# A change to a kernel

A Trainium2 kernel in raw Bass. Each change is traced through the code before it is run; then its result is given, and at the end why.

## The inputs

From the reference program:

~~~python
D_MODEL = 1024
BATCH = 1
SEQ = 256
DEPTH = 2
CHUNK = 64
N_MEM = 256
EPS = 1e-6
MASK_VALUE = -1e30
D_MIX = D_MODEL
HG_HEADS = 4
HG_DIM = D_MIX // 4 // HG_HEADS
D_A = HG_HEADS * HG_DIM
D_B = D_MIX // 4
CONV_W = 3
CONV_GROUPS = 4
D_C = D_MIX - D_A - D_B
MLA_HEADS = 8
MLA_V = D_C // MLA_HEADS
MLA_NOPE = 64
MLA_ROPE = 32
Q_LORA = D_MODEL // 4
KV_LORA = D_MODEL // 8
ROPE_THETA = 10000.0
Q_BLOCK = 128
SPLIT_SIZES = (D_A, D_A, D_A, D_A, D_B, D_B, D_B, Q_LORA, KV_LORA, MLA_ROPE)
D_IN = 4 * D_A + 3 * D_B + Q_LORA + KV_LORA + MLA_ROPE
XA_HEADS = 4
XA_DIM = D_MODEL // XA_HEADS
N_GROUPS = 4
EXPERTS_PER_GROUP = 8
N_EXPERTS = N_GROUPS * EXPERTS_PER_GROUP
TOP_K = 2
D_EXPERT = D_MODEL // 4
kernel_name = 'hybrid_chunk_causal_block'
~~~

The reference program's inputs, by name, type and shape:

~~~text
x: float32 [1, 256, 1024]
mem: float32 [1, 256, 1024]
positions: int32 [1, 256]
norm_mix: float32 [2, 1024]
w_in: float32 [2, 1024, 2208]
hgrn_lower_bounds: float32 [2, 256]
hgrn_norm: float32 [2, 64]
conv_w: float32 [2, 3, 256]
conv_norm: float32 [2, 256]
mla_q_norm: float32 [2, 256]
mla_w_uq: float32 [2, 256, 768]
mla_kv_norm: float32 [2, 128]
mla_w_ukv: float32 [2, 128, 1024]
mla_out_norm: float32 [2, 512]
w_out: float32 [2, 1024, 1024]
norm_cross: float32 [2, 1024]
norm_mem: float32 [2, 1024]
xa_wq: float32 [2, 1024, 1024]
xa_wk: float32 [2, 1024, 1024]
xa_wv: float32 [2, 1024, 1024]
xa_wo: float32 [2, 1024, 1024]
norm_ffn: float32 [2, 1024]
router_group_w: float32 [2, 1024, 4]
router_group_b: float32 [2, 4]
router_expert_w: float32 [2, 4, 1024, 8]
router_expert_b: float32 [2, 4, 8]
expert_w_gate: float32 [2, 32, 1024, 256]
expert_w_up: float32 [2, 32, 1024, 256]
expert_w_down: float32 [2, 32, 256, 1024]
final_norm: float32 [1024]
~~~

## The kernel

This version passes the check below. Parts that the changes do not touch are left out, as marked.

~~~python
from contextlib import ExitStack
import numpy as np
import concourse.bass as bass
from concourse import mybir
F32 = mybir.dt.float32
I32 = mybir.dt.int32
U8 = mybir.dt.uint8
ALU = mybir.AluOpType
ACT = mybir.ActivationFunctionType
AX = mybir.AxisListType
P = 128
L = 2
S = 256
D = 1024
T = S // P
KC = D // P
# ... lines 17 to 20 left out
MH, NOPE, ROPE, MV = 8, 64, 32, 64
# ... lines 22 to 26 left out
NE = NG * EG
FE = 256
SLOTS = 32
QUAD = 4
RING = 6
UNIT = 4096
LEVELS = 5
UNIT_DMAS = 1
LOADED = 16 * UNIT_DMAS
# ... lines 36 to 46 left out
UNIT_NUMBER = {unit[0]: n for n, unit in enumerate(UNITS)}
KEYS_VALUES = [unit[0] for unit in UNITS[:8]]
FIRST_KEYS_VALUES = KEYS_VALUES[:7]
OTHERS = [unit[0] for unit in UNITS[8:]]
# ... lines 51 to 55 left out
UNIT_AT = [0]
for _n in range(len(UNITS)):
    UNIT_AT.append(UNIT_AT[-1] + P * unit_width(_n))
QUADS_PER_STEP = 1
UNITS_PER_QUAD = 6
STEP_UNITS = QUADS_PER_STEP * UNITS_PER_QUAD
DRAIN = 6
EARLY = 6
EARLY_QUAD = 1
EARLY_ORDER = ((0, 1, 3, 2, 4), (0, 1, 5, 3, 2, 4))
assert STEP_UNITS % RING == 0
MOE_STEPS = NE // QUAD // QUADS_PER_STEP
EXPERT_UNITS = NE // QUAD * UNITS_PER_QUAD
QUADS = MOE_STEPS * QUADS_PER_STEP
NEXT_IN_QUAD, NEXT_BEHIND_LAYER = {2: "xk0", 3: "xk1", 4: "xk2", 5: "xk3", 6: "xv0", 7: "xv1"}, ["xv2"]
def units_in_use_order(lay):
    out = []
    for q in range(QUADS):
        ups = {QUADS - 1: 3, DRAIN - 1: 6}.get(q, 4)
        out += [(lay, q * UNITS_PER_QUAD + n) for n in range(ups)]
        if lay == 0 and q in NEXT_IN_QUAD:
            out.append((1, NEXT_IN_QUAD[q]))
        out += [(lay, q * UNITS_PER_QUAD + n) for n in range(ups, 6)]
    return out
def place_units(lay):
    buffers, last_in_ring, last_in_early = {}, [-1] * RING, []
    first_early = (EARLY_QUAD + 1) * UNITS_PER_QUAD - len(EARLY_ORDER[lay])
    for at, unit in enumerate(units_in_use_order(lay)):
        k = unit[1]
        if unit[0] == lay and first_early <= k < (EARLY_QUAD + 1) * UNITS_PER_QUAD:
            buffer = EARLY_ORDER[lay][k - first_early]
        elif unit[0] == lay and last_in_early and last_in_early[0][0] <= last_in_ring[0]:
            buffer = last_in_early.pop(0)[1]
        else:
            buffers[unit] = None
            last_in_ring = last_in_ring[1:] + [at]
            continue
        buffers[unit] = buffer
        if buffer in LOADED_AGAIN[lay]:
            last_in_early.append((at, buffer))
    return buffers
LOADED_AGAIN = ((0, 1, 3, 4), (0, 1, 2, 3, 4, 5))
PLACED = [place_units(lay) for lay in range(L)]
EARLY_USES = [(lay, k, PLACED[lay][lay, k]) for lay in range(L) for k in range(EXPERT_UNITS) if PLACED[lay][lay, k] is not None]
LAST_IN_QUADS = NEXT_IN_QUAD[QUADS - 1]
def early_buffer(lay, k):
    return PLACED[lay][lay, k]
def early_use(lay, k):
    return next(n for n, use in enumerate(EARLY_USES) if use[:2] == (lay, k))
def early_loads(lay, k):
    n = early_use(lay, k)
    by_halves = [use[2] == 4 and use[1] < (EARLY_QUAD + 1) * UNITS_PER_QUAD for use in EARLY_USES]
    return sum(1 + by_halves[m] for m in range(n + 1) if EARLY_USES[m][2] == EARLY_USES[n][2])
def early_freed_by(lay, k):
    n = early_use(lay, k)
    return max(m for m in range(n) if EARLY_USES[m][2] == EARLY_USES[n][2]) + 1
def units_of_quads(lay, quads):
    return [unit for unit in units_in_use_order(lay) if unit[0] == lay and unit[1] // UNITS_PER_QUAD in quads or unit[0] != lay
            and next(q for q in NEXT_IN_QUAD if NEXT_IN_QUAD[q] == unit[1]) in quads]
def expert_ring_units(lay, quads):
    return [unit for unit in units_of_quads(lay, quads) if PLACED[lay][unit] is None]
RING_ORDER, LATER_ROUNDS_AT = [(0, name) for name in FIRST_KEYS_VALUES + OTHERS], []
for _lay in range(L):
    RING_ORDER += expert_ring_units(_lay, range(DRAIN))
    LATER_ROUNDS_AT.append(len(RING_ORDER))
    RING_ORDER += expert_ring_units(_lay, range(DRAIN, QUADS))
    if _lay == 0:
        RING_ORDER += [(1, name) for name in NEXT_BEHIND_LAYER + OTHERS]
RING_AT = {unit: n for n, unit in enumerate(RING_ORDER)}
# ... lines 125 to 138 left out
def shape_tables():
# ... lines 140 to 152 left out
    half = ROPE // 2
    freq = np.float32(10000.0) ** (-np.arange(half, dtype=np.float32) * np.float32(2.0) / np.float32(ROPE))
    put("invfreq", freq[i % half][:, None])
    sine = i // ROPE % 2 == 1
    put("sinsign", np.where(sine & (i % ROPE < half), -1.0, 1.0)[:, None])
# ... lines 158 to 167 left out
    return t, m.reshape(P, LEVELS * P)
# ... lines 169 to 197 left out
def hybrid_trunk(nc, tables, level_masks, a, out):
    with ExitStack() as ctx:
        def sb(name, shape, dt=F32, stack=ctx):
            return stack.enter_context(nc.sbuf_tensor(name, shape, dt))
        def sem(name):
            return ctx.enter_context(nc.semaphore(name))
        ring = [sb(f"ring{n}", [P, UNIT]) for n in range(RING)]
        early = [None] * EARLY
        early[4] = sb("early4", [P, UNIT])
        early[5] = sb("early5", [P, UNIT])
        h = early[4][:, 0:T * D].rearrange("p (t d) -> p t d", t=T)
        qT = early[4][:, T * D:UNIT].rearrange("p (c s) -> p c s", c=KC)
# ... lines 210 to 237 left out
        with ExitStack() as st:
            for n in (2, 3, 1, 0):
                early[n] = sb(f"early{n}", [P, UNIT], F32, st)
# ... lines 241 to 244 left out
        EARLY_REST = 2 * UNIT
# ... lines 246 to 277 left out
        with ExitStack() as st:
# ... lines 279 to 281 left out
            yy = sb("yy", [P, D], F32, st)
            sel = sb("sel", [P, T, QUAD, SLOTS], F32, st)
            comb = sb("comb", [P, T, QUAD, SLOTS], F32, st)
            hid = sb("hid", [P, FE], F32, st)
            turned = states.rearrange("p a b s -> p (a b) s")
            rt = turned.rearrange("p c s -> p (c s)")
# ... lines 288 to 294 left out
        bank = [ctx.enter_context(nc.psum_tensor(f"bank{n}", [P, 512], F32)) for n in range(8)]
        def sums(t, n):
            return bank[4 + 2 * t + n]
# ... lines 298 to 307 left out
        of_experts = ["rounds", "sel_written", "comb_written", "m_gather", "m_up", "m_turn", "m_down", "m_scatter",
                      "xt_ready", "silu", "hid_ready", "turned", "ya_ready", "yv_ready"]
        EXPERTS = [{n: sem(f"{n}{lay}") for n in of_experts} for lay in range(L)]
        LATER_ROUNDS = [{n: sem(f"later_{n}{lay}") for n in of_experts + ["places_moved"]} for lay in range(L)]
        h_moved = sem("h_moved")
        h_back = sem("h_back")
        next_gained = sem("next_gained")
        unit_in = [sem(f"unit_in{n}") for n in range(RING)]
# ... lines 316 to 321 stand in the diff
        x_in = sem("x_in")
        xT_in = sem("xT_in")
        tables_in = sem("tables_in")
        params_in = sem("params_in")
        masks_in = sem("masks_in")
        positions_in = sem("positions_in")
        mem_sumsq = sem("mem_sumsq")
# ... lines 329 to 352 left out
        def _(sp):
            issued = sp.alloc_register("issued")
            sp.reg_mov(issued, 0)
            sp.sem_inc(sp_took, 1)
            def expert_unit(lay, k, dst):
                return dst[:, :], expert_units[bass.ds(lay * EXPERT_UNITS + k, 1)].rearrange("u p x -> p (u x)")
            def load_early(lay, n):
                behind = len(EARLY_ORDER[lay]) - EARLY_ORDER[lay].index(n)
                dst, src = expert_unit(lay, (EARLY_QUAD + 1) * UNITS_PER_QUAD - behind, early[n])
                sp.dma_start(dst, src).then_inc(early_in[n], 16)
            def load_half_early(lay, n, half):
                behind = len(EARLY_ORDER[lay]) - EARLY_ORDER[lay].index(n)
                dst, src = expert_unit(lay, (EARLY_QUAD + 1) * UNITS_PER_QUAD - behind, early[n])
                x = slice(half * UNIT // 2, (half + 1) * UNIT // 2)
                sp.dma_start(dst[:, x], src[:, x]).then_inc(early_in[n], 16)
            def static_unit(base, n):
# ... lines 369 to 371 left out
                if before == "xout0":
                    sp.wait_ge(pe_job, INDEX[of, "xo3"] + 1)
                    load_early(of, 2)
                if before == 0:
                    load_half_early(of, 4, 1)
                    sp.wait_ge(M["normed"], in_layer(of, "normed", 6))
                    sp.wait_ge(h_moved, 2 * T * (of + 1))
                    load_half_early(of, 4, 0)
                sp.wait_ge(unit_free, base + (n + 1))
# ... lines 381 to 387 left out
                if isinstance(name, int):
                    dst, src = expert_unit(lay, name, ring[slot])
                else:
                    k = UNIT_NUMBER[name]
                    dst = ring[slot][:, 0:unit_width(k)]
                    src = fixed_units[lay:lay + 1, UNIT_AT[k]:UNIT_AT[k + 1]].rearrange("l (p x) -> p (l x)", p=P)
                sp.dma_start(dst, src).then_inc(unit_in[slot], 16)
            def load_again(lay, k):
# ... lines 396 to 402 stand in the diff
                        static_unit(base, RING_AT[unit])
                    elif unit[1] >= (EARLY_QUAD + 1) * UNITS_PER_QUAD:
                        load_again(lay, unit[1])
            def step_units(base, lay, j):
                for u in range(STEP_UNITS):
                    slot = (LATER_ROUNDS_AT[lay] + u) % RING
                    sp.wait_ge(unit_free, base + (LATER_ROUNDS_AT[lay] + u + 1))
                    dst, src = expert_unit(lay, j * STEP_UNITS + u, ring[slot])
                    sp.dma_start(dst, src).then_inc(unit_in[slot], 16)
            sp.wait_ge(unit_free, 1)
            first = fixed_units[0, UNIT_AT[0]:UNIT_AT[1]].rearrange("(p h x) -> p h x", p=P, h=2)
            for n in range(2):
                half = slice(n * KC // 2 * S, (n + 1) * KC // 2 * S)
                sp.dma_start(memN.rearrange("p c s -> p (c s)")[:, half], a["mem_turned"][:, half]).then_inc(memT_in[n], 16)
                sp.dma_start(ring[0][:, half], first[:, n]).then_inc(first_half_in if n == 0 else unit_in[0], 16)
            static_unit(0, 1)
            sp.dma_start(kT.rearrange("p c s -> p (c s)").rearrange("p (t d) -> p t d", t=T),
                         a["mem"].rearrange("b (t p) d -> p (b t) d", p=P)).then_inc(mem_in, 16)
            sp.dma_start(tab[:, :], tables[:, :]).then_inc(tables_in, 16)
            sp.dma_start(h[:, :, :], a["x"].rearrange("b (t p) d -> p (b t) d", p=P)).then_inc(x_in, 16)
            static_unit(0, 2)
            sp.dma_start(uT.rearrange("p c s -> p (c s)"), a["x_turned"][:, :]).then_inc(xT_in, 16)
            for lay in range(L):
                base = 0 if lay == 0 else sp.snap(issued)
                if lay:
                    quads_units(base, lay - 1, range(DRAIN, QUADS))
# ... lines 429 to 431 left out
                sp.wait_ge(sp_rounds, lay + 1)
                r = sp.value_load(rounds_i[0:1, 0:1], min_val=1, max_val=8)
                sp.sem_inc(sp_took, 1)
                with sp.If(r > 1):
                    with sp.Fori(1, r):
                        with sp.Fori(0, MOE_STEPS) as j2:
                            base_j = sp.snap(issued)
                            step_units(base_j, lay, j2)
                            sp.reg_add(issued, issued, STEP_UNITS)
            base = sp.snap(issued)
            quads_units(base, L - 1, range(DRAIN, QUADS))
            rows_out = out.rearrange("b (t p) d -> p (b t) d", p=P)
            for t in range(T):
                sp.wait_ge(first_scaled, t + 1)
                sp.dma_start(rows_out[:, t, 0:D // 2], result[:, t, 0:D // 2]).then_inc(stored, 16)
                sp.wait_ge(second_scaled, t + 1)
                sp.dma_start(rows_out[:, t, D // 2:D], result[:, t, D // 2:D]).then_inc(stored, 16)
            sp.wait_ge(stored, 16 * 2 * T)
        @block.tensor
        def _(pe):
            ring_base = pe.alloc_register("ring_base")
            pe.reg_mov(ring_base, 0)
            pe.sem_inc(unit_free, RING)
# ... lines 455 to 458 left out
            def begin(name, of=None):
# ... lines 460 to 464 left out
                return bank[JOBS[n][3]]
            def opened(name):
                return bank[JOBS[INDEX[lay, name]][3]]
            def after(name):
                wait_emptied(lay, name)
            def wait_number(base, n):
                pe.wait_ge(unit_in[n % RING], base + LOADED * (n // RING + 1))
            def wait_unit(base, name, of=None):
                wait_number(base, RING_AT[lay if of is None else of, name])
            def transposes(prefix, src, t, halves=(0, 1)):
                pe.wait_ge(M["normed"], in_layer(lay, "normed", {"mix": 0, "cross": 2}[prefix] + t + 1))
                for n in halves:
                    o = begin(f"{prefix}_xt{2 * t + n}")
                    for c in range(4):
                        mm = pe.transpose(o[:, c * P:c * P + P], src[:, t, 4 * n + c], ident)
# ... lines 480 to 491 left out
            def level(lv):
                pe.wait_ge(M["levels_ready"], in_layer(lay, "levels_ready", lv + 1))
                halves = [begin(f"lv{lv}e"), begin(f"lv{lv}o")]
                for t in range(T):
                    for pair in range(2):
                        x = (t * 2 + pair) * P
                        for odd in range(2):
                            lo = CHUNK * odd
                            mm = pe.matmul(halves[odd][:, x:x + P], kl[lo:lo + HD, pair, t * P:t * P + P],
# ... lines 501 to 542 left out
            def free_unit(name, of=None):
                pe.wait_ge(pe_job, INDEX[lay if of is None else of, name] + 1)
                pe.sem_inc(unit_free, 1)
            def unit_memory(base, n, buffer, loads):
                if buffer is None:
                    wait_number(base, n)
                    return ring[n % RING]
                pe.wait_ge(early_in[buffer], LOADED * loads)
                return early[buffer]
            def freed(buffer):
                return unit_free if buffer is None else early_free
            def gather(E, q):
                pe.wait_ge(E["sel_written"], q + 1)
                for half in range(2):
                    for c in range(4):
                        for t in range(T):
                            mm = pe.matmul(bank[half][:, c * P:c * P + P], hn[:, t, half * 4 + c],
                                           sel[:, t].rearrange("p e s -> p (e s)"), start=(t == 0), stop=(t == T - 1))
                    mm.then_inc(E["m_gather"], 1)
            def gather_tile(t, half):
                for c in range(4):
                    mm = pe.matmul(bank[half][:, c * P:c * P + P], hn[:, t, half * 4 + c], sel[:, t].rearrange("p e s -> p (e s)"),
                                   start=(t == 0 and c == 0), stop=(t == T - 1), skip_group_check=(c > 0))
                return mm
            def up(E, q, base, units, free_before, part=range(4)):
                for n in part:
                    number, buffer, loads = units[n]
                    if n % 2 == 0:
                        pe.wait_ge(E["xt_ready"], q * 2 + (n // 2 + 1))
                    w = unit_memory(base, number, buffer, loads).rearrange("p (w e c f) -> p e w c f", e=QUAD, w=2, c=2)
                    for c in range(2):
                        for e in range(QUAD):
                            mm = pe.matmul(bank[2][32 * e:32 * e + 32, :], xT[:, 2 * n + c, 32 * e:32 * e + 32],
                                           w[:, e, :, c], start=(n == 0 and c == 0), stop=(n == 3 and c == 1), tile_position=(0, 32 * e))
                        if n == 0 and c == 0 and free_before is not None:
                            pe.wait_ge(E["m_down"], q * 2)
                            pe.sem_inc(free_before, 1)
                    if n == 3:
                        mm.then_inc(E["m_up"], 1)
                    else:
                        mm.then_inc(freed(buffer), 1)
            def turn(E, q, odd, free_up, behind_job=None):
                pe.wait_ge(E["hid_ready"], q + 1)
                if behind_job is not None:
                    free_unit(behind_job, 1)
                pe.sem_inc(free_up, 1)
                of_hid, of_comb = bank[2][:, 256 - 256 * odd:512 - 256 * odd], bank[2][:, 256 * odd:256 * odd + 256]
                for c in range(2):
                    pe.transpose(of_hid[:, c * P:c * P + P], hid[:, c * P:c * P + P], ident)
                pe.wait_ge(E["comb_written"], q + 1)
# ... lines 593 to 605 stand in the diff
                                           start=(c == 0), stop=(c == 1), tile_position=(0, 32 * e))
                        if n == 0 and c == 0 and behind_job is not None:
                            free_unit(behind_job, 1)
                        if n == 1 and c == 0:
                            pe.wait_ge(E["m_down"], q * 2 + 1)
                            pe.sem_inc(freed(units[0][1]), 1)
                    mm.then_inc(E["m_down"], 1)
            def add_rows(E, q, odd, t, n, last=False):
# ... lines 614 to 619 stand in the diff
            def last_down_and_scatter(E, base, units):
                q = QUADS - 1
# ... lines 622 to 630 stand in the diff
            def spread_rstd(n, diagonals):
                pe.matmul(bank[7][:, n * S:(n + 1) * S], tb("ones"), diagonals, start=True, stop=True).then_inc(rows_turned, 1)
            lay = 0
            o = begin("xk0")
            w = slot_view("xk0")
            for k in range(2):
                for c in range(KC):
                    if k == 0 and c % 2 == 0:
                        pe.wait_ge(mem_gained, c // 2 + 1)
                    if k == 0 and c == 0:
                        pe.wait_ge(first_half_in, LOADED)
# ... lines 642 to 662 left out
            for lay in range(L):
                E = EXPERTS[lay]
# ... lines 665 to 716 left out
                for c in range(KC):
                    rows = slice(2 * ROPE * (c % 2), 2 * ROPE * (c % 2) + 2 * ROPE)
                    mm = pe.matmul(o[rows, 0:S], w[:, c, P:P + 2 * ROPE], uT[:, c], start=(c < 2), stop=(c >= KC - 2),
                                   tile_position=(0, 2 * ROPE * (c % 2)))
# ... lines 721 to 736 left out
                for pair in range(2):
                    for t in range(T):
                        for odd in range(2):
                            hx = (2 * pair + odd) * HD
                            mm = pe.matmul(o[64 * odd:64 * odd + 64, pair * S + t * P:pair * S + t * P + P],
                                           ih[:, t, hx:hx + HD], sacc[:, odd, t, pair], start=True, stop=True)
# ... lines 743 to 826 left out
                for n in range(2):
                    o = begin(f"mo{n}")
                    for t in range(T):
                        for k in range(4):
                            hx = 4 * n + k
                            dst = o[64 * (k % 2):64 * (k % 2) + 64, (k // 2) * S + t * P:(k // 2) * S + (t + 1) * P]
                            for kt in range(t + 1):
                                mm = pe.matmul(dst, mV[:, kt, hx * MV:(hx + 1) * MV], mpt1[:, kt, hx] if t else mpt0[:, hx],
# ... lines 835 to 877 left out
                def outputs(t):
                    after(f"xt{2 * t + 1}")
                    for n in range(2):
                        o = begin(f"xo{2 * t + n}")
                        for k in range(4):
                            ch = 4 * n + k
                            for kt in range(T):
                                mm = pe.matmul(o[:, k * P:(k + 1) * P], vv[:, kt, ch * P:(ch + 1) * P], pT[:, kt, ch // 2, t * P:t * P + P],
                                               start=(k == 0 and kt == 0), stop=(kt == 1), skip_group_check=(k > 0))
# ... lines 887 to 950 left out
                for half in range(2):
                    gather_tile(1, half).then_inc(E["m_gather"], 1)
                def units_of(q, first, behind):
                    ks = [q * UNITS_PER_QUAD + n for n in range(first, behind)]
                    return [(RING_AT.get((lay, k)), early_buffer(lay, k), 0 if early_buffer(lay, k) is None else early_loads(lay, k)) for k in ks]
                def later_rounds(S, r):
                    with pe.If(r > 1):
                        with pe.Fori(MOE_STEPS, r * MOE_STEPS) as step:
                            base_j = pe.snap(ring_base)
                            pe.reg_add(ring_base, ring_base, LOADED * STEP_UNITS // RING)
                            for g in range(QUADS_PER_STEP):
                                q = step * QUADS_PER_STEP + (g - QUADS)
                                at = LATER_ROUNDS_AT[lay] + g * UNITS_PER_QUAD
# ... lines 964 to 966 left out
                                down(S, q, base_j, [(at + n, None, 0) for n in range(4, 6)])
                                pe.wait_ge(S["m_down"], q * 2 + 2)
                                pe.sem_inc(unit_free, 1)
                                for t in range(T):
                                    scatter(S, q, g % 2, t)
                for q in range(QUADS - 1):
                    up(E, q, base, units_of(q, 0, 4), freed(units_of(q - 1, 5, 6)[0][1]) if q and q != DRAIN else None)
# ... lines 974 to 981 left out
                    turn(E, q, q % 2, freed(units_of(q, 3, 4)[0][1]))
# ... lines 983 to 993 left out
                    down(E, q, base, units_of(q, 4, 6), name if q + 1 != DRAIN else None, q + 1 != DRAIN)
                    if q + 1 == DRAIN:
                        for t in range(T):
                            scatter(E, q, q % 2, t)
                        pe.wait_ge(E["m_down"], q * 2 + 2)
                        pe.sem_inc(freed(units_of(q, 5, 6)[0][1]), 1)
# ... lines 1000 to 1006 left out
                q, ups = QUADS - 1, units_of(QUADS - 1, 0, 4)
                up(E, q, base, ups, freed(units_of(q - 1, 5, 6)[0][1]), (0,))
# ... lines 1009 to 1020 left out
                    pe.wait_ge(next_gained, 1)
                    wait_unit(base, name, 1)
                    v1 = begin(name, 1)
                    part_of_values(name, v1, 1, 0, 13)
                up(E, q, base, ups, None, (3,))
                if name is not None:
                    part_of_values(name, v1, 1, 13, 2 * KC).then_inc(pe_job, 1)
                if lay == L - 1:
# ... lines 1029 to 1035 stand in the diff
            steps = [0]
            def tick():
                steps[0] += 1
                return 1
            def settle():
                act.wait_ge(M["act_step"], steps[0])
            def job(name, of=None):
                n = INDEX[lay if of is None else of, name]
                act.wait_ge(pe_job, n + 1)
                return bank[JOBS[n][3]]
            def sum_squares(src, junk, t, ready=None):
                for n in range(2):
                    if ready:
                        act.wait_ge(dve_emptied, emptied(lay, f"{ready}{2 * t + n}"))
                    half = slice(n * D // 2, (n + 1) * D // 2)
                    act.activation(junk[:, half], src[:, t, half], ACT.Square, scale=D ** -0.5,
                                   accum_out=ss[:, 2 * t + n:2 * t + n + 1]).then_inc(M["sumsq"], 1)
            def sum_squares_by_halves(junk, of=None):
                for n in range(2):
# ... lines 1055 to 1061 stand in the diff
                act.wait_ge(M["meansq"], in_layer(lay, "meansq", k + t + 1))
                act.activation(nt[:, t:t + 1], ms[:, t:t + 1], ACT.Ln).then_inc(M["act_step"], tick())
                settle()
                act.activation(rs0[:, t:t + 1], nt[:, t:t + 1], ACT.Exp, scale=-0.5).then_inc(M["rstd0"], 1)
            def last_half_rstd():
                act.wait_ge(M["meansq"], in_layer(lay, "meansq", 6))
                act.wait_ge(M["sumsq"], in_layer(lay, "sumsq", 12))
# ... lines 1069 to 1071 left out
            def copy_out(name, dst, src=None, of=None):
                o = job(name, of)
                act.activation(dst, o[:, :] if src is None else src(o), ACT.Copy).then_inc(act_emptied, 1)
            def keep_memory(of, name):
# ... lines 1076 to 1080 left out
                else:
                    o = job(name, 0)
                    for t in range(T):
                        act.activation(vv[:, t, S * n:S * n + S], o[:, t * S:(t + 1) * S], ACT.Copy,
                                       scale=mem_rs[:, t:t + 1]).then_inc(M["act_step"], tick())
                    settle()
                    act.sem_inc(act_emptied, 1)
            def group_rstd(name, dst, n, done):
                o = job(name)
                act.activation(dst, o[:, :], ACT.Ln, bias=tb("eps"), scale=1.0 / n).then_inc(act_emptied, 1)
                act.wait_ge(act_emptied, emptied(lay, name))
                act.activation(dst, dst, ACT.Exp, scale=-0.5).then_inc(done, 1)
# ... lines 1093 to 1111 left out
            for lay in range(L):
                E = EXPERTS[lay]
                row = slice(lay, lay + 1)
# ... lines 1115 to 1124 left out
                else:
                    for t in range(T):
                        act.wait_ge(M["normed"], in_layer(lay, "normed", t + 1))
                        for n in range(2):
                            act.activation(h[:, t, 512 * n:512 * n + 512], sums(t, n)[:, :], ACT.Copy).then_inc(h_back, 1)
# ... lines 1130 to 1157 left out
                act.activation(lat[:, 2], o[:, 0:S], ACT.Copy).then_inc(act_emptied, 1)
# ... lines 1159 to 1174 left out
                for n in range(2):
                    o = job(f"mk{n}")
                    for odd in range(2):
                        rows = slice(NOPE * odd, NOPE * odd + NOPE)
                        i = act.activation(mkT[rows, 4 * n + odd:4 * n + odd + 3:2], o[rows, :].rearrange("p (c s) -> p c s", c=2), ACT.Copy)
                        i.then_inc(M["act_step"], tick())
                    settle()
                    act.sem_inc(act_emptied, 1)
# ... lines 1183 to 1213 left out
                def exponentials(t):
                    for n in range(2 * t, 2 * t + 2):
# ... lines 1216 to 1223 left out
                        act.sem_inc(act_emptied, 1)
# ... lines 1225 to 1233 left out
                def start_sums(t, n):
                    act.wait_ge(dve_emptied, emptied(lay, f"xout{2 * t + n}"))
                    act.wait_ge(dve_emptied, emptied(lay, ("xo2", "xo3", "xout1", "xout2")[2 * t + n]))
                    act.activation(sums(t, n)[:, :], h[:, t, 512 * n:512 * n + 512], ACT.Copy).then_inc(h_moved, 1)
                for t in range(T):
# ... lines 1239 to 1246 left out
                    act.activation(hn[:, t].rearrange("p c k -> p (c k)"), h[:, t], ACT.Copy, scale=rs[:, t:t + 1]).then_inc(M["normed"], 1)
# ... lines 1248 to 1251 left out
                load_tables(SILU_TABLES)
                def gates(E, q):
                    act.wait_ge(E["m_up"], q + 1)
                    act.activation(hid[:, :], bank[2][:, 0:FE], ACT.Silu).then_inc(E["silu"], 1)
                def keep_turns(E, q, odd):
                    act.wait_ge(E["m_turn"], q + 1)
                    act.activation(turned[:, 2 * odd:2 * odd + 4].rearrange("p c s -> p (c s)"), bank[2][:, :], ACT.Copy).then_inc(E["turned"], 1)
# ... lines 1259 to 1267 stand in the diff
                    with act.If(r > 1):
                        with act.Fori(MOE_STEPS, r * MOE_STEPS) as step:
                            for g in range(QUADS_PER_STEP):
                                q = step * QUADS_PER_STEP + (g - QUADS)
                                gates(S, q)
                                keep_turns(S, q, g % 2)
                                first_outputs(S, q)
                for q in range(QUADS):
                    gates(E, q)
                    keep_turns(E, q, q % 2)
                    if lay == 0 and q in NEXT_IN_QUAD and q + 1 != DRAIN:
                        keep_memory(1, NEXT_IN_QUAD[q])
                    if q + 1 == QUADS:
# ... lines 1281 to 1287 stand in the diff
                        later_rounds(LATER_ROUNDS[lay])
            sum_squares_by_halves(hn.rearrange("p t c k -> p t (c k)"), L - 1)
            act.wait_ge(M["meansq"], in_layer(L, "meansq", 1))
            act.activation(nt[:, :], ms[:, :], ACT.Ln).then_inc(M["act_step"], tick())
            settle()
            act.activation(rs0[:, :], nt[:, :], ACT.Exp, scale=-0.5).then_inc(M["rstd0"], 1)
            act.wait_ge(last_rstd, 1)
            for t in range(T):
                act.activation(result[:, t, 0:D // 2], result[:, t, 0:D // 2], ACT.Copy, scale=rs[:, t:t + 1]).then_inc(first_scaled, 1)
        @block.vector
        def _(dve):
# ... lines 1299 to 1306 left out
            def job(name):
                n = INDEX[lay, name]
                dve.wait_ge(pe_job, n + 1)
                return bank[JOBS[n][3]]
# ... lines 1311 to 1318 left out
            def refine(k, t):
                col = slice(t, t + 1)
# ... lines 1321 to 1326 left out
            def norm_tile(dst, k, t):
                refine(k, t)
                dve.tensor_scalar(dst.rearrange("p (c k) -> p c k", c=KC), h[:, t].rearrange("p (k c) -> p c k", c=KC),
                                  rs[:, t:t + 1], None, ALU.mult).then_inc(M["normed"], 1)
            def keep_transposes(prefix, gain, t, halves=(0, 1)):
                for n in halves:
# ... lines 1333 to 1360 left out
            dve.sem_inc(lb_x, 1)
# ... lines 1362 to 1395 left out
            dve.tensor_copy(mem_rows, bank[7][:, 0:S]).then_inc(setup_done, 1)
# ... lines 1397 to 1403 left out
            for lay in range(L):
                E = EXPERTS[lay]
# ... lines 1406 to 1411 left out
                if lay == 0:
# ... lines 1413 to 1421 left out
                    for c in range(KC):
                        dve.scalar_tensor_tensor(uT[:, c], uT[:, c], gains[:, 0, c:c + 1], bank[7][:, S:2 * S], ALU.mult, ALU.mult).then_inc(x_ready, 1)
                else:
                    for t in range(T):
                        refine(0, t)
                        for n in range(2):
                            i = dve.tensor_scalar(nrow[:, t].rearrange("p (c k) -> p c k", c=KC)[:, :, 64 * n:64 * n + 64],
                                                  sums(t, n).rearrange("p (k c) -> p c k", c=KC), rs[:, t:t + 1], None, ALU.mult)
# ... lines 1430 to 1474 left out
                def keep_level(lv):
                    for odd in range(2):
                        o = job(f"lv{lv}{'eo'[odd]}")
                        gone(dve.copy_predicated(sacc[:, odd].rearrange("p t c s -> p (t c) s"),
# ... lines 1479 to 1500 left out
                dve.sem_inc(M["qk_state"], 1)
                keep_level(4)
                dve.wait_ge(dve_emptied, emptied(lay, "lv4o"))
                dve.sem_inc(M["scores_done"], 1)
# ... lines 1505 to 1509 left out
                dve.sem_inc(M["ktok_scaled"], 1)
# ... lines 1511 to 1523 left out
                for odd in range(2):
                    rows = slice(2 * ROPE * odd, 2 * ROPE * odd + 2 * ROPE)
                    st(dve.tensor_tensor(kpr[rows, :], o[rows, 0:S], ropeT[rows, 1 - odd], ALU.mult))
                settle()
                dve.sem_inc(dve_emptied, 1)
                dve.wait_ge(dve_emptied, emptied(lay, "kp"))
                dve.sem_inc(M["kp_turned"], 1)
# ... lines 1531 to 1535 left out
                dve.sem_inc(M["lat_ready"], 1)
                o0, o1 = job("u0"), job("u1")
                def diag(x, pair, odd):
                    return x[64 * odd:64 * odd + 64, pair * P + 64 * odd:pair * P + 64 * odd + 64]
                for odd in range(2):
                    for pair in range(2):
                        lo = slice(64 * odd, 64 * odd + 64)
                        st(dve.tensor_copy(states[lo, 0, pair, lo], diag(o0, pair, odd)))
                for ch, (o, off) in ((1, (o1, 0)), (2, (o0, 2))):
                    settle()
                    for odd in range(2):
                        for pair in range(2):
                            lo = slice(64 * odd, 64 * odd + 64)
                            st(dve.scalar_tensor_tensor(states[lo, ch, pair, lo], states[lo, ch - 1, pair, lo],
                                                        small[lo, 48 + 4 * pair + ch:49 + 4 * pair + ch], diag(o, pair + off, odd), ALU.mult, ALU.add))
                settle()
                dve.sem_inc(dve_emptied, 2)
                dve.sem_inc(M["state_ready"], 1)
                o = job("ksum")
                for odd in range(2):
                    rows = slice(NOPE * (1 - odd), NOPE * (1 - odd) + NOPE)
                    st(dve.tensor_copy(mkT[rows, odd::2], o[rows, 0:S].unsqueeze(1).broadcast_to([NOPE, MH // 2, S])))
                settle()
                dve.sem_inc(dve_emptied, 1)
                dve.sem_inc(M["mla_k"], 1)
# ... lines 1561 to 1565 left out
                dve.sem_inc(M["mixed"], 1)
# ... lines 1567 to 1576 left out
                dve.sem_inc(M["o_sum"], 1)
# ... lines 1578 to 1582 left out
                dve.sem_inc(M["mla_q"], 1)
# ... lines 1584 to 1586 left out
                dve.sem_inc(M["mixed"], 1)
                for t, mp in enumerate((mp0, mp1)):
                    keys = P * (t + 1)
                    per = 4 if t == 0 else 2
                    for n in range(2 if t == 0 else 4):
                        o = job(f"ms{n if t == 0 else 2 + n}")[:, :].rearrange("p (k s) -> p k s", k=per)
                        dst = mp[:, n * per:(n + 1) * per]
                        st(dve.tensor_scalar(dst[:, :, 0:keys - 64], o[:, :, 0:keys - 64], QK ** -0.5, None, ALU.mult))
                        dve.wait_ge(M["dve_step"], steps[0])
                        gone(dve.tensor_scalar(dst[:, :, keys - 64:keys], o[:, :, keys - 64:keys], QK ** -0.5, tb("chunkmask"), ALU.mult, ALU.add))
# ... lines 1597 to 1610 left out
                dve.sem_inc(M["mixed"], 1)
# ... lines 1612 to 1642 left out
                dve.sem_inc(M["ffn_rstd"], 1)
# ... lines 1644 to 1659 left out
                def first_largest(x, top, t, n, equal):
                    col = slice(t, t + 1)
# ... lines 1662 to 1667 left out
                def choose(t):
                    col = slice(t, t + 1)
# ... lines 1670 to 1685 left out
                    dve.sem_inc(M["r_chosen"], 1)
# ... lines 1687 to 1692 left out
                def first_slots(t, written):
                    dve.tensor_tensor(sel[:, t], place[:, t, 0:QUAD].unsqueeze(2).broadcast_to([P, QUAD, SLOTS]),
                                      tb("low_numbers")[:, NE - SLOTS:NE].unsqueeze(1).broadcast_to([P, QUAD, SLOTS]), ALU.is_equal).then_inc(written, 1)
# ... lines 1696 to 1708 left out
                dve.sem_inc(M["ffn_rstd"], 1)
# ... lines 1710 to 1712 left out
                ne = QUADS_PER_STEP * QUAD
                def slot_matrix(E, q, places, e):
                    dve.tensor_tensor(sel[:, :], places[:, :, e].unsqueeze(3).broadcast_to([P, T, QUAD, SLOTS]),
                                      tb("low_numbers")[:, NE - SLOTS:NE].unsqueeze(1).unsqueeze(1).broadcast_to([P, T, QUAD, SLOTS]),
                                      ALU.is_equal).then_inc(E["sel_written"], 1)
                def weighted_slots(E, q, e):
                    dve.wait_ge(E["sel_written"], q + 1)
                    dve.tensor_tensor(comb[:, :], sel[:, :], combine[:, :, e].unsqueeze(3).broadcast_to([P, T, QUAD, SLOTS]),
                                      ALU.mult).then_inc(E["comb_written"], 1)
                def experts(q):
                    return slice(q * QUAD, (q + 1) * QUAD)
                def keep_inputs(E, q):
                    for half in range(2):
                        dve.wait_ge(E["m_gather"], q * 2 + (half + 1))
                        dve.tensor_tensor(xT[:, 4 * half:4 * half + 4], bank[half][:, :].rearrange("p (c s) -> p c s", c=4),
                                          gains[:, 3, 4 * half:4 * half + 4].unsqueeze(2).broadcast_to([P, 4, P]), ALU.mult).then_inc(E["xt_ready"], 1)
                def hidden(E, q):
                    dve.wait_ge(E["silu"], q + 1)
                    dve.tensor_tensor(hid[:, :], hid[:, :], bank[2][:, FE:2 * FE], ALU.mult).then_inc(E["hid_ready"], 1)
                def second_outputs(E, q):
                    dve.wait_ge(E["m_down"], q * 2 + 2)
                    dve.tensor_copy(yy[:, 512:1024], bank[1][:, :]).then_inc(E["yv_ready"], 1)
# ... lines 1735 to 1738 left out
                dve.sem_inc(M["r_exp"], 2)
# ... lines 1740 to 1760 left out
                def later_rounds(S):
                    r = dve.value_load(rounds_i[0:1, 0:1], min_val=1, max_val=8)
                    with dve.If(r > 1):
                        dve.tensor_copy(later_place[:, :, :], place[:, :, :]).then_inc(S["places_moved"], 1)
                        with dve.Fori(MOE_STEPS, r * MOE_STEPS) as step:
# ... lines 1766 to 1771 left out
                            for g in range(QUADS_PER_STEP):
                                q = step * QUADS_PER_STEP + (g - QUADS)
                                e = bass.ds(first + g * QUAD, QUAD)
# ... lines 1775 to 1778 left out
                                second_outputs(S, q)
                dve.wait_ge(E["comb_written"], 1)
                slot_matrix(E, 1, place, experts(1))
                def count_rounds():
# ... lines 1783 to 1792 left out
                    dve.sem_inc(sp_rounds, 1)
                for q in range(QUADS):
# ... lines 1795 to 1797 left out
                    if q + 1 not in (DRAIN, QUADS):
# ... lines 1799 to 1801 left out
                    if q + 2 not in (DRAIN, DRAIN + 1, QUADS, QUADS + 1):
                        dve.wait_ge(E["comb_written"], q + 2)
                        slot_matrix(E, q + 2, place, experts(q + 2))
                    if q + 1 != QUADS:
                        second_outputs(E, q)
# ... lines 1807 to 1814 left out
            for t in range(T):
                dve.wait_ge(M["sumsq"], in_layer(L, "sumsq", t + 1))
                st(dve.tensor_tensor(result[:, t, 0:D // 2], sums(t, 0)[:, :], last_gain[0], ALU.mult))
# ... lines 1818 to 1823 left out
            for t in range(T):
                col = slice(t, t + 1)
# ... lines 1826 to 1829 left out
            dve.sem_inc(last_rstd, 1)
            for t in range(T):
                dve.scalar_tensor_tensor(result[:, t, D // 2:D], sums(t, 1)[:, :], rs[:, t:t + 1], last_gain[1], ALU.mult, ALU.mult).then_inc(second_scaled, 1)
        @block.gpsimd
        def _(pool):
# ... lines 1835 to 1847 left out
            pool.sem_inc(angles, 1)
# ... lines 1849 to 1852 left out
def reduced_angles(engine, step, dst, positions, angle, turns, part_of, frequency, quarter, halfpi):
# ... lines 1854 to 1858 left out
    src = angle
    for part in (6.28125, 0.0019340515136718750, 2 * np.pi - 6.28125 - 0.0019340515136718750):
        step(engine.tensor_scalar(part_of, turns, -float(part), None, ALU.mult))
        step(engine.tensor_tensor(dst, part_of, src, ALU.add))
        src = dst
    step(engine.tensor_scalar(dst, dst, halfpi, 3.1415925, ALU.add, ALU.min))
    step(engine.tensor_scalar(dst, dst, -3.1415925, None, ALU.max))
def pack_turned(x):
    return x.reshape(S, P, KC).transpose(1, 2, 0).reshape(P, KC * S)
def pack_params(a):
    def chunks(x, n):
        return x.reshape(L, n, P).transpose(2, 0, 1)
    parts = [a[n].reshape(L, P, KC).transpose(1, 0, 2) for n in ("norm_mix", "norm_cross", "norm_mem")]
    parts.append(chunks(a["norm_ffn"], KC))
    parts.append(np.concatenate([a["hgrn_norm"]] * (P // HD), axis=1).reshape(L, P, 1).transpose(1, 0, 2))
    parts += [chunks(a["conv_norm"], 2), chunks(a["mla_q_norm"], 2), chunks(a["mla_kv_norm"], 1), chunks(a["mla_out_norm"], 4)]
    parts.append(a["conv_w"].reshape(L, 3, 2, P).transpose(3, 0, 1, 2).reshape(P, L, 6))
    parts.append(chunks(a["hgrn_lower_bounds"], 2))
    return np.concatenate(parts, axis=2)
def pack_router(a):
    w = np.concatenate([a["router_group_w"], a["router_expert_w"].transpose(0, 2, 1, 3).reshape(L, D, NE)], axis=2)
    b = np.concatenate([a["router_group_b"], a["router_expert_b"].reshape(L, NE)], axis=1)
    return w.reshape(L, KC, P, NG + NE).transpose(0, 2, 1, 3).reshape(L, P, KC * (NG + NE)), b
def pack_fixed_units(a):
    half = ROPE // 2
    swapped = lambda x: np.concatenate([x[..., half:], x[..., :half]], axis=-1)
# ... lines 1885 to 1887 left out
    q = a["mla_w_uq"].reshape(L, -1, MH // 2, 2, QK)
    nope, pe = q[..., :NOPE], q[..., NOPE:]
    even = np.concatenate([nope, pe, swapped(pe)], axis=-1)[:, :, :, 0]
    odd = np.concatenate([pe, swapped(pe), nope], axis=-1)[:, :, :, 1]
    a["mla_w_uq"] = np.stack([even, odd], axis=3).reshape(L, -1, MH * QROWS)
    kv = a["mla_w_ukv"].reshape(L, -1, MH, NOPE + MV)
    a["mla_w_ukv"] = np.concatenate([kv[..., :NOPE].reshape(L, -1, MH * NOPE), kv[..., NOPE:].reshape(L, -1, MH * MV)], axis=2)
    out = np.empty((L, UNIT_AT[-1]), np.float32)
    for n, (name, w, n0, n1, rows) in enumerate(UNITS):
        x = a[w][:, :, n0:n1]
        rows_in = x.shape[1]
        if rows == "(p c)":
            x = x.reshape(L, P, rows_in // P, n1 - n0)
        else:
            x = x.reshape(L, rows_in // P, P, n1 - n0).transpose(0, 2, 1, 3)
        out[:, UNIT_AT[n]:UNIT_AT[n + 1]] = x.reshape(L, -1)
    return out
def pack_expert_units(a):
    nq = NE // QUAD
    out = np.empty((L, nq, UNITS_PER_QUAD, P, UNIT), np.float32)
# ... lines 1908 to 1914 stand in the diff
_PACKED = ["w_in", "mla_w_uq", "mla_w_ukv", "w_out", "xa_wq", "xa_wk", "xa_wv", "xa_wo",
           "expert_w_gate", "expert_w_up", "expert_w_down"]
def kernel(**inputs):
    import numpy as _np
    import concourse.bacc as _bacc
    from concourse import mybir as _mybir
    from concourse.bass_utils import run_bass_kernel_spmd as _run
# ... lines 1922 to 1941 left out
~~~

## The check

Each version is built for the chip and then run in the instruction-level simulator with its race detector on. The run must end, and the outputs must be finite and agree with the reference within bounds. A version can fail by a data race, a semaphore race, a deadlock, NaN or inf, wrong values, a read of memory that it has not written, or a refusal by the build. The simulator fills memory that was never written with NaN and refuses most reads of bytes that still belong to an earlier tile.

## Change 1, to the kernel above

~~~diff
--- before.py
+++ after.py
@@ -316,6 +316,7 @@
         early_in = [sem(f"early_in{n}") for n in range(EARLY)]
         unit_free = sem("unit_free")
         early_free = sem("early_free")
+        last_quarter_in = sem("last_quarter_in")
         memT_in = [sem(f"memT_in{n}") for n in range(2)]
         first_half_in = sem("first_half_in")
         mem_in = sem("mem_in")
@@ -396,7 +397,12 @@
                 n = early_buffer(lay, k)
                 sp.wait_ge(early_free, early_freed_by(lay, k))
                 dst, src = expert_unit(lay, k, early[n])
-                sp.dma_start(dst, src).then_inc(early_in[n], 16)
+                if k == EXPERT_UNITS - 1:
+                    for half in range(2):
+                        x = slice(half * UNIT // 2, (half + 1) * UNIT // 2)
+                        sp.dma_start(dst[:, x], src[:, x]).then_inc(last_quarter_in if half else early_in[n], 16)
+                else:
+                    sp.dma_start(dst, src).then_inc(early_in[n], 16)
             def quads_units(base, lay, quads):
                 for unit in units_of_quads(lay, quads):
                     if PLACED[lay][unit] is None:
@@ -593,13 +599,15 @@
                 for t in range(T):
                     mm = pe.transpose(of_comb[:, t * P:t * P + P], comb[:, t].rearrange("p e s -> p (e s)"), ident)
                 mm.then_inc(E["m_turn"], 1)
+            def down_view(unit):
+                return unit.rearrange("p (h e c x) -> p e c h x", h=2, e=QUAD, c=2)
             def down(E, q, base, units, behind_job=None, next_gathered=False, halves=(0, 1)):
                 pe.wait_ge(E["turned"], q + 1)
                 for n in halves:
                     number, buffer, loads = units[n]
                     if next_gathered:
                         pe.wait_ge(E["xt_ready"], (q + 1) * 2 + (n + 1))
-                    w = unit_memory(base, number, buffer, loads).rearrange("p (e c x) -> p e c x", e=QUAD, c=2)
+                    w = down_view(unit_memory(base, number, buffer, loads))
                     for c in range(2):
                         for e in range(QUAD):
                             mm = pe.matmul(bank[n][32 * e:32 * e + 32, :], turned[:, 2 + c, 32 * e:32 * e + 32], w[:, e, c],
@@ -614,6 +622,27 @@
                 pe.wait_ge(E["ya_ready"] if n == 0 else E["yv_ready"], q + 1)
                 pe.matmul(sums(t, n)[:, :], turned[:, 4 * odd + t], yy[:, n * 512:n * 512 + 512],
                           start=False, stop=last, skip_group_check=True).then_inc(E["m_scatter"], 1)
+            def last_quarter(E, units, n):
+                q = QUADS - 1
+                number, buffer, loads = units[1]
+                w = down_view(unit_memory(None, number, buffer, loads))
+                if n:
+                    pe.wait_ge(last_quarter_in, LOADED * (lay + 1))
+                x = slice(n * S, n * S + S)
+                for c in range(2):
+                    for e in range(QUAD):
+                        mm = pe.matmul(bank[1][32 * e:32 * e + 32, x], turned[:, 2 + c, 32 * e:32 * e + 32], w[:, e, c, n],
+                                       start=(c == 0), stop=(c == 1), tile_position=(0, 32 * e))
+                    if n == 0 and c == 0:
+                        pe.wait_ge(E["m_down"], q * 2 + 1)
+                        pe.sem_inc(freed(units[0][1]), 1)
+                mm.then_inc(E["m_down"], 1)
+            def add_last_quarter(E, odd, t, n):
+                q = QUADS - 1
+                pe.wait_ge(E["yv_ready"], q + n + 1)
+                x = slice(n * S, n * S + S)
+                pe.matmul(sums(t, 1)[:, x], turned[:, 4 * odd + t], yy[:, 512 + n * S:512 + n * S + S],
+                          start=False, stop=True, skip_group_check=True).then_inc(E["m_scatter"], 1)
             def scatter(E, q, odd, t):
                 for n in range(2):
                     add_rows(E, q, odd, t, n)
@@ -622,9 +651,10 @@
                 down(E, q, base, units, halves=(0,))
                 add_rows(E, q, q % 2, 0, 0, True)
                 add_rows(E, q, q % 2, 1, 0, True)
-                down(E, q, base, units, halves=(1,))
-                add_rows(E, q, q % 2, 0, 1, True)
-                add_rows(E, q, q % 2, 1, 1, True)
+                for n in range(2):
+                    last_quarter(E, units, n)
+                    for t in range(T):
+                        add_last_quarter(E, q % 2, t, n)
             def keep_busy(into, n):
                 for _ in range(n):
                     pe.matmul(bank[into][:, 0:P], ident, tb("before"), start=True, stop=True)
@@ -1029,7 +1059,7 @@
                     keep_busy(3, 3)
                 turn(E, q, q % 2, freed(ups[3][1]), name)
                 last_down_and_scatter(E, base, units_of(q, 4, 6))
-                pe.wait_ge(E["m_down"], q * 2 + 2)
+                pe.wait_ge(E["m_down"], q * 2 + 3)
                 pe.sem_inc(freed(units_of(q, 5, 6)[0][1]), 1)
         @block.scalar
         def _(act):
@@ -1055,7 +1085,7 @@
                     half = slice(n * D // 2, (n + 1) * D // 2)
                     for t in range(T):
                         if of is not None:
-                            act.wait_ge(EXPERTS[of]["m_scatter"], 4 * (QUADS - 1) + (2 * n + t + 1))
+                            act.wait_ge(EXPERTS[of]["m_scatter"], 4 * (QUADS - 1) + (4 * n + t + 1))
                         act.activation(junk[:, t, half], h[:, t, half] if of is None else sums(t, n)[:, :], ACT.Square, scale=D ** -0.5,
                                        accum_out=ss[:, 2 * t + n:2 * t + n + 1]).then_inc(M["sumsq"], 1)
             def first_rstd(k, t):
@@ -1259,9 +1289,12 @@
                 def first_outputs(E, q):
                     act.wait_ge(E["m_down"], q * 2 + 1)
                     act.activation(yy[:, 0:512], bank[0][:, :], ACT.Copy).then_inc(E["ya_ready"], 1)
-                def second_outputs(E, q):
-                    act.wait_ge(E["m_down"], q * 2 + 2)
-                    act.activation(yy[:, 512:1024], bank[1][:, :], ACT.Copy).then_inc(E["yv_ready"], 1)
+                def last_outputs(E):
+                    q = QUADS - 1
+                    for n in range(2):
+                        x = slice(n * S, n * S + S)
+                        act.wait_ge(E["m_down"], q * 2 + n + 2)
+                        act.activation(yy[:, 512 + n * S:512 + n * S + S], bank[1][:, x], ACT.Copy).then_inc(E["yv_ready"], 1)
                 def later_rounds(S):
                     act.wait_ge(E["rounds"], 1)
                     r = act.value_load(rounds_i[0:1, 0:1], min_val=1, max_val=8)
@@ -1281,7 +1314,7 @@
                         load_tables(LN_EXP_TABLES)
                     first_outputs(E, q)
                     if q + 1 == QUADS:
-                        second_outputs(E, q)
+                        last_outputs(E)
                     if q + 1 == DRAIN:
                         if lay == 0:
                             keep_memory(1, NEXT_IN_QUAD[q])
@@ -1908,7 +1941,7 @@
     for k, name in enumerate(("expert_w_gate", "expert_w_up")):
         x = a[name].reshape(L, nq, QUAD, 4, 2, P, FE).transpose(0, 1, 3, 5, 2, 4, 6).reshape(L, nq, 4, P, QUAD, 2 * FE)
         out.reshape(L, nq, UNITS_PER_QUAD, P, 2, QUAD, 2 * FE)[:, :, 0:4, :, k] = x
-    x = a["expert_w_down"].reshape(L, nq, QUAD, 2, P, 2, 512).transpose(0, 1, 5, 4, 2, 3, 6)
+    x = a["expert_w_down"].reshape(L, nq, QUAD, 2, P, 2, 2, S).transpose(0, 1, 5, 4, 6, 2, 3, 7)
     out[:, :, 4:6] = x.reshape(L, nq, 2, P, UNIT)
     return out.reshape(L * EXPERT_UNITS, P, UNIT)
 _INS = ["x", "mem", "positions", "final_norm"]
~~~

### Trace

1. Hunks in order.
 - New semaphore `last_quarter_in`.
 - `load_again`: unit `k == 47` is loaded as two column halves of 2048. The first counts on `early_in[n]`, the second on `last_quarter_in`.
 - `down_view`: the layout of a down unit becomes (h e c x).
 - `last_quarter` and `add_last_quarter`: bank 1 and `sums(t,1)` (banks 5 and 7) are handled in halves of 256 columns. `m_down`, `yv_ready` and `m_scatter` are touched.
 - `last_down_and_scatter` calls the new helpers.
 - The PE wait before the last free goes from `m_down` 16 to 17.
 - `sum_squares_by_halves`: `2 * n` becomes `4 * n`.
 - ACT `second_outputs` becomes `last_outputs`.
 - Host packing of `expert_w_down` changes.

2. Does unit 47 sit in an early buffer in both layers? `last_quarter` passes base `None`, and only `load_again` increments `last_quarter_in`, so a ring placement would break it.
 - Layer 0: k0–6 go to the ring and k7–11 to buffers 0, 1, 3, 2, 4. At position 12 the ring history is [1..6] against head 7, so the ring is used up to k16. k17–20 then take 0, 1, 3, 4; k26–29 take 0, 1, 3, 4; k35–38 take 0, 1, 3, 4.
 - The tail of layer 0: k39, xv0, k40, k41 and k42 go to the ring. k43 takes buffer 0 (38 <= 39), and k44 and xv1 go to the ring. The history is then [44,45,46,47,49,50], so k45, k46, k47 take 1, 3, 4 (40, 41, 42 <= 44).
 - Layer 1: groups of six alternate ring and early. k42–47 take 0, 1, 5, 3, 2, 4, because 30 <= 36.
 - Unit 47 is therefore in buffer 4 in both layers, and `wait_number(None, ...)` is never reached.

3. Counts on `early_in[4]`. Layer 0 loads k11 by halves (32), k20 (48), k29 (64), k38 (80), and the first half of k47 (96). `early_loads(0, 47)` is 2+1+1+1+1 = 6, and 6*16 = 96. Layer 1 adds k11 by halves, k23, k35 and k47, giving 11 loads and 176. Both agree. `last_quarter_in` reaches 16 and then 32 against `LOADED * (lay + 1)` with `LOADED` = 16. The layer 1 load waits on `early_free` behind layer 0's use, so it cannot supply layer 0's increments. Each wait is for the full count, as the Trainium skill's DMA page demands.

4. Can anything overwrite buffer 4 while the second half arrives or is read? Buffer 4 also holds `h` (columns 0:2048) and `qT`. The layer 1 copy back into `h` waits on `normed`, which needs row statistics, and the last of those wait for `m_scatter` 33 and 34. Those scatters follow both `last_quarter` calls in PE order, and the second call waited for `last_quarter_in`. The TensorE page states that matmuls start and end in program order, so the DMA landing and both reads precede the overwrite. The next load into the buffer waits on `early_free`, incremented only after `m_down` 17. There is still one increment per use: k46 at `m_down` 15, k47 at 17.

5. Layout. Host: `reshape(L, nq, QUAD, 2, P, 2, 2, S)` has axes (L, nq, e, c, p, n, h, x). Transpose (0,1,5,4,6,2,3,7) gives (L, nq, n, p, h, e, c, x). `down_view` reads "p (h e c x)" with x = 4096/16 = 256, so the two match, and columns 0:2048 are exactly h = 0. `w[:, e, c]` in `down` is [P, 2, 256] against 512 output columns. That is the same form as `w[:, e, :, c]` in `up`. `down` in the later rounds goes through the same view. `w[:, e, c, n]` is [P, 256] for `bank[1][32e:32e+32, x]`, which also matches.

6. `m_down` in the last quad, q = 7. It stands at 14 before. `down(..., halves=(0,))` makes it 15, `last_quarter` n=0 makes it 16 and n=1 makes it 17. ACT waits: `first_outputs` 15, `last_outputs` 16 and 17. The PE wait inside `last_quarter` is 15, and the closing wait is q*2+3 = 17. All are reachable in order.

7. `yv_ready`: DVE `second_outputs` runs for q 0..6 and gives 7. ACT gives 8 and 9. `add_last_quarter` waits q+n+1 = 8 and 9. ACT's eighth increment follows `m_down` 16, behind the earlier scatters in PE order, which themselves waited for DVE's increments. Each of the two waits therefore has one increment that can meet it.

8. Is there a PSUM collision on bank 1? After n=0 signals 16, ACT reads columns 0:256 while PE has n=1 still to write into columns 256:512 of the same bank and quadrants. The PSUM page says even disjoint columns collide. PE's next instruction is `add_last_quarter` n=0, which waits for `yv_ready` 8, posted when ACT's read completes. Only then does `last_quarter` n=1 write. The collision is closed by `pe.wait_ge(E["yv_ready"], q + n + 1)`.

9. Written bits in bank 1. `start=(c == 0)` at n=1 clears the whole bank in each quadrant, but the n=0 group has finished and been read, and data is not cleared. Within a call the four quadrants each get a start at c=0 and accumulate at c=1. `sums(t,1)` uses `start=False` as before. Its columns carried earlier scatters across all 512, so halves add correctly.

10. `yy`: ACT writes 768:1024 at `m_down` 17, behind PE's reads of 512:768. These are disjoint. The first write, at `m_down` 16, follows earlier scatter reads in PE order.

11. `m_scatter` in quad 7 starts at 28. `add_rows` n=0 gives 29 and 30; the new adds give 31, 32 (n=0) and 33, 34 (n=1). ACT waits 28+4n+t+1: 29, 30, 33, 34. At 33 both halves of bank 5 are complete, and PE then writes bank 7. At 34 bank 7 is complete. No read meets a partial sum or a PE write to its bank. Whether left-out lines wait on late `m_scatter` values is not visible.

12. Deadlock check on the ends: ACT issues `first_outputs`, then `last_outputs`, then the sums of squares. PE alternates quarter, wait, scatter. SP issues both halves back to back. No cycle appears. The removed ACT `second_outputs` had one printed caller, now replaced; DVE keeps its own definition.

13. Weighing: no fault was found. The riskiest new access is ACT's read of half of bank 1 beside PE's write of the other half, and the `yv_ready` wait in `add_last_quarter` closes it. The buffer 4 placement that the code assumes holds in both layers. What remains uncertain lies in left-out lines. The forecast is a pass.

Verdict before the run: it passes the check (chance of passing: 90 in 100).

### Result

The version passed the check. It also gave the right result on a Trainium2 chip.

## Why change 1 passed

A near version failed with a semaphore race:

~~~text
SemaphoreRace: PE (I-2624) waits for semaphore $218 early_in4 >= 96, which can be met by SP (I-321) (incremented it to 96) and also by SP (I-322) (incremented it to 112): on hardware the wait may pass after either.
~~~

From that version to this one:

~~~diff
--- before.py
+++ after.py
@@ -105,5 +105,5 @@
 def early_loads(lay, k):
     n = early_use(lay, k)
-    by_halves = [use[2] == 4 and use[1] < (EARLY_QUAD + 1) * UNITS_PER_QUAD or use[1] == EXPERT_UNITS - 1 for use in EARLY_USES]
+    by_halves = [use[2] == 4 and use[1] < (EARLY_QUAD + 1) * UNITS_PER_QUAD for use in EARLY_USES]
     return sum(1 + by_halves[m] for m in range(n + 1) if EARLY_USES[m][2] == EARLY_USES[n][2])
 def early_freed_by(lay, k):
@@ -317,4 +317,5 @@
         unit_free = sem("unit_free")
         early_free = sem("early_free")
+        last_quarter_in = sem("last_quarter_in")
         memT_in = [sem(f"memT_in{n}") for n in range(2)]
         first_half_in = sem("first_half_in")
@@ -400,5 +401,5 @@
                     for half in range(2):
                         x = slice(half * UNIT // 2, (half + 1) * UNIT // 2)
-                        sp.dma_start(dst[:, x], src[:, x]).then_inc(early_in[n], 16)
+                        sp.dma_start(dst[:, x], src[:, x]).then_inc(last_quarter_in if half else early_in[n], 16)
                 else:
                     sp.dma_start(dst, src).then_inc(early_in[n], 16)
@@ -625,5 +626,7 @@
                 q = QUADS - 1
                 number, buffer, loads = units[1]
-                w = down_view(unit_memory(None, number, buffer, loads - 1 + n))
+                w = down_view(unit_memory(None, number, buffer, loads))
+                if n:
+                    pe.wait_ge(last_quarter_in, LOADED * (lay + 1))
                 x = slice(n * S, n * S + S)
                 for c in range(2):
@@ -649,7 +652,6 @@
                 add_rows(E, q, q % 2, 0, 0, True)
                 add_rows(E, q, q % 2, 1, 0, True)
-                last_quarter(E, units, 0)
-                last_quarter(E, units, 1)
                 for n in range(2):
+                    last_quarter(E, units, n)
                     for t in range(T):
                         add_last_quarter(E, q % 2, t, n)
~~~

The easiest place to break is the first wait on unit 47, the last down unit. Its two half loads are issued back to back and can be in flight together.

In the near version both halves count on `early_in[n]`. Buffer 4 takes k11 in halves (32), then k20 (48), k29 (64), k38 (80), and the halves of k47 (96, 112). The first quarter waits for `loads - 1 + n`, which is 7 - 1 + 0 = 6 loads, or 96. The message names that wait, `early_in4 >= 96`, and the increments to 96 and 112.

The rule is on the DMA page and matches the message: a DMA's 16 increments come from engines that finish independently, so with two DMAs on one semaphore the second half's increments can fill the count before the first half has landed.

Here `then_inc(last_quarter_in if half else early_in[n], 16)` gives each half its own semaphore. `early_loads` counts k47 once, so the first wait is 6 * 16 = 96, which needs every increment issued so far. The second is `pe.wait_ge(last_quarter_in, LOADED * (lay + 1))`, 16 then 32. Layer 1's load of k47 comes only behind `early_free`, so it cannot supply layer 0's count. The same diff also puts the `add_last_quarter` calls between the two quarters; that order is what step 8 rests on, and it plays no part in the wait that the message names. A chip run of the near version: not run.

The trace in hindsight. The forecast was right. Step 3 decided it: it recounted 96 and 176 on `early_in[4]` and 16 and 32 on the new semaphore, and tied layer 1's load to `early_free`. Step 2's placement recounts to buffer 4 for k47 in both layers. Steps 6, 7 and 11 also recount: `m_down` 15, 16, 17; `yv_ready` 8, 9; `m_scatter` 29 to 34. Step 4 has a false sentence, that the next load into buffer 4 waits on `early_free`. After layer 0's k47 that load is layer 1's k11, issued by `load_half_early`, which has no such wait; the printed waits in `static_unit` that hold it are those on `pe_job` for `xo3`, on `unit_free`, on `normed` and on `h_moved`. The conclusion survives, because PE reaches layer 1's `xo3` only after both of layer 0's quarters.

Step 4's chain from `normed` back to the last `m_scatter` values rests partly on left-out lines, and step 11 says that late `m_scatter` waits may lie unseen. The pass and the correct chip result show no failure there, though they do not print those lines.

To carry over. When one load is split into two DMAs so that a consumer can start on the first part, check that the first part's wait cannot be filled by the second part's increments: give each part in flight its own semaphore and recount the loads per buffer.
